# A change to a kernel

A Trainium2 kernel in raw Bass. Each change is traced through the code before it is run; then its result is given, and at the end why.

## The inputs

From the reference program:

~~~python
D_MODEL = 1024
BATCH = 1
SEQ = 256
DEPTH = 2
DEC_BATCH = 8
DEC_SEQ = 4
PAST_LEN = 2048
PAGE_SIZE = 128
W_A = D_MODEL // 2
CONV_A = 3
W_B = D_MODEL // 2
POOL_WINDOWS = (2, 4, 8, 16)
N_POOL_GROUPS = len(POOL_WINDOWS)
POOL_GROUP = W_B // N_POOL_GROUPS
POOL_BUF = max(POOL_WINDOWS) - 1
W_C = D_MODEL
LRU_HEADS = 8
LRU_HEAD_DIM = W_C // LRU_HEADS
CONV_C = 4
LRU_C = 8.0
W_D = D_MODEL // 2
CONV_D = 31
N_BRANCH = 4
IN_A = 3 * W_A
IN_B = W_B
IN_C = 2 * W_C
IN_D = 2 * W_D
IN_G = N_BRANCH * D_MODEL
OFF_B = IN_A
OFF_C = OFF_B + IN_B
OFF_D = OFF_C + IN_C
OFF_G = OFF_D + IN_D
IN_TOTAL = OFF_G + IN_G
PEER_HEADS = 8
N_KEYS = 128
N_EXPERTS = N_KEYS * N_KEYS
KEY_DIM = 128
PEER_TOPK = 16
PEER_BLOCK = 256
EPS = 1e-6
kernel_name = 'hybrid_conv_pool_rglru_conformer_peer_step'
~~~

The reference program's inputs, by name, type and shape:

~~~text
x_prompt: float32 [1, 256, 1024]
x_sample: float32 [8, 4, 1024]
state_conv_a: float32 [2, 8, 2, 512]
state_pool: float32 [2, 8, 15, 512]
state_conv_c: float32 [2, 8, 3, 1024]
state_lru_h: float32 [2, 8, 1024]
state_conv_d: float32 [2, 8, 30, 512]
norm1_g: float32 [2, 1024]
w_in: float32 [2, 1024, 9216]
b_gate: float32 [2, 4096]
conv_a_w: float32 [2, 3, 512]
pool_w: float32 [2, 4, 128, 128]
pool_scale: float32 [2, 512]
conv_c_w: float32 [2, 4, 1024]
conv_c_b: float32 [2, 1024]
lru_wa: float32 [2, 8, 128, 128]
lru_ba: float32 [2, 1024]
lru_wi: float32 [2, 8, 128, 128]
lru_bi: float32 [2, 1024]
lru_lambda: float32 [2, 1024]
conv_d_w: float32 [2, 31, 512]
conv_d_b: float32 [2, 512]
ln_d_g: float32 [2, 512]
ln_d_b: float32 [2, 512]
w_pa: float32 [2, 512, 1024]
w_pb: float32 [2, 512, 1024]
w_pc: float32 [2, 1024, 1024]
w_pd: float32 [2, 512, 1024]
w_out: float32 [2, 1024, 1024]
norm2_g: float32 [2, 1024]
peer_wq: float32 [2, 1024, 2048]
peer_keys: float32 [2, 8, 2, 128, 128]
peer_u: float32 [2, 16384, 1024]
peer_v: float32 [2, 16384, 1024]
final_g: float32 [1024]
~~~

## The kernel

This version passes the check below. Parts that the changes do not touch are left out, as marked.

~~~python
from contextlib import ExitStack
import concourse.bass as bass
from concourse import mybir
F32 = mybir.dt.float32
F32R = mybir.dt.float32r
U32 = mybir.dt.uint32
ALU = mybir.AluOpType
ACT = mybir.ActivationFunctionType
AX = mybir.AxisListType
P = 128
DM = 1024
KC = DM // P
TP, NB, TS = 256, 8, 4
T = TP + NB * TS
DEPTH = 2
EPS = 1e-6
RING = 4
W_A = W_B = W_D = DM // 2
CA = W_A // P
CC = DM // P
CONV = {"a": 3, "c": 4, "d": 31}
POOL_BUF = 15
PAD = {"a": 2, "b": POOL_BUF, "c": 3, "d": 30}
CHUNKS = {"a": CA, "b": CA, "c": CC, "d": CA}
LRU_C = 8.0
HEADS, TOPK, NKEYS = 8, 16, 128
HK = HEADS * TOPK
HC = HEADS * 2
# ... lines 29 to 38 left out
PCOL = {}
_n = 0
for _name, _w in PARAMS:
    PCOL[_name] = _n
    _n += _w
NPAR = _n
# ... lines 45 to 52 stand in the diff
FIRST, _n = {}, 0
# ... lines 54 to 59 stand in the diff
def number(name, g, s):
# ... lines 61 to 67 stand in the diff
HALF = NKEYS // 2
BATCHES = T // 4
GGROUPS = T // 8 // RING
# ... lines 71 to 76 stand in the diff
        self.eng, self.sem, self.n, self.var = eng, sem, 0, 0
    def did(self, ins):
        ins.then_inc(self.sem, 1)
        self.n += 1
    def settle(self):
        self.eng.wait_ge(self.sem, self.n + self.var)
    def restart(self):
        self.eng.wait_ge(self.sem, self.n)
        self.eng.sem_clear(self.sem)
        self.n = 0
    def loop(self, count, body, per):
        before = self.n
        with self.eng.Fori(0, count) as i:
            self.var = i * per
            body(i)
            assert self.n == before + per, (self.n - before, per)
        self.var = 0
        self.n = before + per * count
def build(nc, x_in, params_in, final_in, pool_first, ext_in, h0_in, w_in, w_pool, w_lru, w_ab, w_c, w_d, w_out,
          w_q, w_keys, w_u, w_v, x_keep, y_out, ext_out, h_out):
    with ExitStack() as ctx:
        def sem(name):
            return ctx.enter_context(nc.semaphore(name))
# ... lines 100 to 102 left out
        def place(name, offset, shape, dt=F32):
            n = 1
            for d in shape:
                n *= d
            assert offset + n <= words, name
            return nc.alloc_sbuf_tensor_at(name, [P] + list(shape), dt, offset=start + 4 * offset)
        o_x = NKEYS * T
        xh = place("xn_high", o_x, [KC, T], F32R)
        xl = place("xn_low", o_x + KC * T, [KC, T], F32R)
# ... lines 112 to 116 left out
        def keep(name, shape, dt=F32):
            n = 1
            for d in shape:
                n *= d
            at = cursor[0]
            cursor[0] += (n + 7) // 8 * 8
            return place(name, at, shape, dt)
        par = keep("par", [NPAR])
# ... lines 125 to 130 stand in the diff
        routed = keep("routed", [TILES, 3, HK])
        denom = keep("denom", [TILES * HEADS])
        selT = keep("selT", [3, T])
# ... lines 134 to 145 left out
        def over(name, slot, c, dt=F32, skip=0):
            return place(name, offs[slot] + skip * T, [c, T], dt)[:, :, :]
        d_val, d_gate, cd = over("d_val", "d_val", CA), over("d_gate", "d_gate", CA), over("cd", "cd", CA)
        ua = over("ua", "ua", 3 * CA)
        xconv, yg, rg, ig, aa = (over(n, n, CC) for n in ("xconv", "yg", "rg", "ig", "aa"))
        p_b, y_a, prod = over("p_b", "p_b", CA), over("y_a", "y_a", CA), over("prod", "prod", 4)
        y_b = over("y_b", "p_b", CA)
        wins = [place(f"win{i}", offs["d_gate"] + i * 512, [row("b")])[:, :] for i in range(2)]
        gates = over("gates", "yg", KC)
# ... lines 155 to 161 stand in the diff
                "b": (over("yb_high", "yb_high", CA, F32R), over("yb_low", "yb_low", CA, F32R)),
                "c": (over("yc_high", "aa", CC, F32R), over("yc_low", "ig", CC, F32R)),
                "d": (over("yd_high", "d_val", CA, F32R), over("yd_low", "d_gate", CA, F32R)),
                "merged": (over("merged_high", "xconv", KC, F32R), over("merged_low", "yg", KC, F32R)),
                "x": (xh[:, :, :], xl[:, :, :])}
        stat = place("stat", o_stat, [2, T])
        h_last = place("h_last", o_stat + 2 * T, [CC, 1 + NB])
        h0 = place("h0", o_stat + 2 * T + 72, [CC, NB])
        h0a = place("h0a", o_stat + 2 * T + 136, [CC, NB])
# ... lines 171 to 178 stand in the diff
        eq = place("eq", o_r + 6144, [HK * TOPK])[:, :]
        s_work = eq.rearrange("p (c i) -> p c i", c=HC)
        cand = place("cand", o_r + 8192, [HEADS, 256])
# ... lines 182 to 191 left out
        one1 = [[place(f"one1_{h}{b}", o_one[h] + b * 512, [4, P]) for b in range(2)] for h in range(2)]
        one2 = [[place(f"one2_{h}{b}", o_one[h] + (2 + b) * 512, [4, HALF]) for b in range(2)]
                for h in range(2)]
# ... lines 195 to 200 stand in the diff
        high_done, low_done = sem("high_done"), sem("low_done")
        half_done = sem("half_done")
        evacuated = sem("evacuated")
# ... lines 204 to 216 stand in the diff
            sem(n) for n in ("turned", "turned_out", "onehots", "spread", "spread_out", "peer_done", "peer_added"))
        stored, v_step, route_step = sem("stored"), sem("v_step"), sem("route_step")
# ... lines 219 to 230 left out
            return v[:, :, :, lo:lo + TS] if c is None else v[:, :, lo:lo + TS]
        def by_seq(v):
# ... lines 233 to 275 stand in the diff
                               allow_small_or_imprecise_dtypes=True)
                nc.gpsimd.memset(ident[:, :], 0.0).then_inc(setup_made, 1)
                pool.wait_ge(setup_made, 1)
                nc.gpsimd.affine_select(out=ident[:, :], in_=ident[:, :], compare_op=ALU.not_equal, fill=1.0, base=0,
                                        pattern=[[-1, P]], channel_multiplier=1).then_inc(setup_made, 1)
                pool.wait_ge(setup_made, 2)
        with nc.Fori(0, DEPTH) as layer:
            with nc.Block() as block:
                @block.sync
                def _(sp):
                    def load(name, g, s, src, free=True):
                        if free:
                            sp.wait_ge(low_done, 2 * number(name, g, s) - 2 * RING + 2)
                        width = WIDTH[name][s]
                        sp.dma_start(raw[s][:, 0:width, :], src.rearrange("p (k m) -> p k m", k=width))\
                          .then_inc(landed[s], 16)
# ... lines 292 to 314 left out
                    with sp.Fori(0, 2) as g:
                        for s in range(RING):
                            load("OUT", g, s, w_out[layer, 4 * g + s])
                    with sp.Fori(0, 4) as g:
# ... lines 319 to 326 stand in the diff
                        for s in range(RING):
                            load("VA", g, s, w_v[layer, 4 * g + s])
                    sp.wait_ge(x_saved, 16)
                    sp.wait_ge(half_done, 2 * number("VB", 2, 0))
                    sp.dma_start(x_back[:, :, :], x_keep.rearrange("p (k t) -> p k t", k=KC)).then_inc(x_loaded, 16)
# ... lines 332 to 335 left out
                def _(pool):
                    for m in "abcd":
                        last = nc.gpsimd.memset(ext[m][:, :, 0:PAD[m]], 0.0)
                    last.then_inc(padded, 1)
                    def low(grp, s, width=8):
                        for half in range(width // 4):
                            n = 2 if width == 4 else 1
                            pool.wait_ge(high_done, 8 * grp + (2 * s + half + n))
                            slot = 2 * (s % 2) + half
                            nc.gpsimd.tensor_tensor(w_low[slot][:, :, :], raw[s][:, 4 * half:4 * half + 4, :],
                                                    w_high[slot][:, :, :].bitcast(F32), ALU.subtract)\
                              .then_inc(low_done, n)
                    def full_groups(first, count):
                        with pool.Fori(0, count) as g:
                            for s in range(RING):
                                low(g + first, s)
                    def narrow_group(name, g):
                        for s in range(RING):
                            low(group(name, g), s, WIDTH[name][s])
                    full_groups(0, 5)
                    narrow_group("S", 0)
                    full_groups(FIRST["D"], 5)
# ... lines 358 to 366 stand in the diff
                    def product(out, high, low, moving, start, stop):
                        m_high, m_low = moving
                        nc.tensor.matmul(out, high, m_high, start=start, stop=False)
                        nc.tensor.matmul(out, high, m_low, start=False, stop=False)
                        return nc.tensor.matmul(out, low, m_high, start=False, stop=stop)
                    def halves(name, g, s):
                        width = WIDTH[name][s]
                        for half in range(width // 4):
                            n = 2 if width == 4 else 1
                            pe.wait_ge(low_done, 2 * number(name, g, s) + (half + n))
                            slot = 2 * (s % 2) + half
                            yield 4 * half, w_high[slot], w_low[slot], n
                    def tile(name, g, s, out, src, evac=True, first=None):
                        if evac and name != "B":
                            pe.wait_ge(evacuated, RING * g + (EVAC[name] + s - RING + 1))
                        width = WIDTH[name][s]
                        high, low = pair[src]
                        for k0, wh, wl, n in halves(name, g, s):
                            for k in range(4):
                                if first is not None:
                                    pe.wait_ge(first[0], first[1] + k0 + k + 1)
# ... lines 388 to 396 stand in the diff
                    n = 0
                    for s, src in enumerate(("p_b", "xconv", "xconv", "xconv")):
                        pe.wait_ge(pooled if s == 0 else c_conv, 1)
                        high, low = pair[src]
                        for k0, wh, wl, count in halves("S", 0, s):
                            k0 += 4 * (s == 3)
                            for k in range(4):
                                if n >= 4:
                                    pe.wait_ge(extra_out, n - 3)
                                last = product(res[4 + n % 4], wh[:, k, :], wl[:, k, :],
                                               (high[:, k0 + k, :], low[:, k0 + k, :]), True, True)
                                n += 1
                                last.then_inc(*((extra_done, 1) if k < 3 else (half_done, count)))
                    with pe.Fori(0, 2) as g:
                        for s in range(RING):
                            tile("D", g, s, res[s], "x")
                    with pe.Fori(0, 3) as g:
                        for s in range(RING):
                            tile("A", g, s, res[s], "x")
# ... lines 416 to 430 left out
                        tile("DG", 0, s, res[s], "x", evac=False)
                    pe.wait_ge(d_conv, 1)
                    for k in range(CA):
                        last = nc.tensor.matmul(res[4], ones[:, :], cd[:, k, :], start=(k == 0), stop=(k == CA - 1))
                    last.then_inc(ln_sum1, 1)
                    for s in range(RING):
                        tile("DG", 1, s, res[s], "x")
                    pe.wait_ge(ln_squared, 1)
                    for k in range(CA):
                        last = nc.tensor.matmul(res[4], ones[:, :], d_gate[:, k, :], start=(k == 0), stop=(k == CA - 1))
                    last.then_inc(ln_sum2, 1)
                    pe.wait_ge(y_ready, 4)
                    with pe.Fori(0, 2) as g:
                        for s in range(RING):
                            pe.wait_ge(gates_free, 4 * g + (3 * KC - 1 + s))
                            tile("DP", g, s, res[4 + s], "d", evac=False)
                    for s in range(RING):
# ... lines 448 to 459 stand in the diff
                        for _, wh, wl, count in halves("KEYS", 0, s):
                            for tt in range(TILES):
                                if n >= 4:
                                    pe.wait_ge(scores_out, n - 3)
                                for c in range(4):
# ... lines 465 to 467 left out
                                    last = product(out, qh, ql, (wh[:, c, :], wl[:, c, :]), True, True)
                                n += 1
                                last.then_inc(*((scores_done, 1) if tt < TILES - 1 else (half_done, count)))
# ... lines 471 to 477 stand in the diff
                        for tt in range(TILES):
                            r = TILE_ROWS[tt]
                            last = nc.tensor.transpose(bank[4 + j][:, tt * P:tt * P + r], routed[0:r, tt, j, :],
                                                       ident[0:r, 0:r])
                    last.then_inc(turned, 1)
                    def gates_of(stage, pair_number):
                        for b in range(2):
# ... lines 485 to 487 left out
                            for t in range(4):
                                last = nc.tensor.matmul(bank[6 + b][:, t * HALF:(t + 1) * HALF], one1[stage][b][:, t, :],
                                                        one2[stage][b][:, t, :], start=True, stop=True)
                            last.then_inc(spread, 1)
# ... lines 492 to 494 left out
                            tile("U", g + UGATED, s, res[s], "x")
# ... lines 496 to 500 left out
                    def va_period(n, first=False):
                        for j in range(VA_PERIOD):
                            for c0, wh, wl, signal in halves("VA", 3 * n + j // RING, j % RING):
# ... lines 504 to 508 left out
                                last.then_inc(half_done, signal)
                            gates_of(1, VA_PERIOD * n + j)
                    def vb_group(g, first=False, end=False):
                        for s in range(RING):
                            pe.wait_ge(c_low_out, RING * g + (VA_KEYS + s + 1))
                            for c0, wh, wl, signal in halves("VB", g, s):
                                for c in range(c0, c0 + 4):
                                    last = block_product(c, s, wh[:, c - c0, :], wl[:, c - c0, :],
                                                         start=(first and s == 0 and c >= VA_CHUNKS),
                                                         stop=(end and s == RING - 1 and c < VA_CHUNKS))
                                last.then_inc(half_done, signal)
                    def vc_group(g, end=False):
                        for s in range(RING):
                            for c0, wh, wl, signal in halves("VC", g, s):
                                for c in range(4):
                                    slot, odd = divmod(c0 + c, 2)
                                    if odd == 0:
                                        pe.wait_ge(c_low_out, 4 * RING * g + (NKEYS + 4 * s + slot + 1))
# ... lines 527 to 532 stand in the diff
                        va_period(n)
                    pe.wait_ge(spread_out, 2 * BATCHES + 2)
                    vb_group(0, first=True)
                    with pe.Fori(1, GROUPS["VB"] - 1) as g:
                        vb_group(g)
                    vb_group(GROUPS["VB"] - 1, end=True)
# ... lines 539 to 544 stand in the diff
                    def split(grp, s, width=8):
                        act.wait_ge(landed[s], 16 * grp + 16)
                        for half in range(width // 4):
                            if not (isinstance(grp, int) and RING * grp + s < 2):
                                act.wait_ge(half_done, 8 * grp + (2 * s + half - 3))
                            A(w_high[2 * (s % 2) + half][:, :, :], raw[s][:, 4 * half:4 * half + 4, :], ACT.Copy)\
                                .then_inc(high_done, 2 if width == 4 else 1)
                    def ahead(name, g, s, following=(8, 8)):
                        if s < 2:
                            split(group(name, g), s + 2, WIDTH[name][s + 2])
                        else:
                            split(group(name, g) + 1, s - 2, following[s - 2])
                    def step(name, g, s, out, func=ACT.Copy, following=(8, 8), signal=evacuated, **kw):
# ... lines 558 to 564 stand in the diff
                        act.dma_start(ext[m][:, :, PAD[m] + TP:PAD[m] + TP + w], ext_in[m][layer])\
                           .then_inc(ext_loaded, 16)
# ... lines 567 to 573 stand in the diff
                        ahead(name, g, s)
                        act.wait_ge(half_done, 2 * number(name, g, s) + 2)
                        A(prompt_of(ext[m], m, c), bank[s][:, 0:TP], ACT.Copy)
                        A(samples_of(ext[m], m, c), by_seq(bank[s][:, 0:T]), ACT.Copy).then_inc(evacuated, 1)
                    for s in range(RING):
                        into_ext("b", "B", 0, s, s)
                    for g in range(2):
                        for s in range(RING):
                            into_ext("c", "C", g, s, 4 * g + s)
                        if g == 0:
                            act.wait_ge(softplus_arg, 1)
                            A(lru[:, 1, :], lru[:, 0, :], ACT.Exp, scale=-1.0).then_inc(softplus_exp, 1)
                    for g in range(2):
                        for s in range(RING):
                            step("C", 2 + g, s, yg[:, 4 * g + s, :], ACT.Gelu_apprx_tanh,
                                 following=(8, 8) if g == 0 else WIDTH["S"][:2])
# ... lines 590 to 642 left out
                    for m in "bcda":
                        act.dma_start(ext_out[m][layer], ext[m][:, :, TP:TP + tail(m)]).then_inc(stored, 16)
                    act.dma_start(h_out[layer], h_last[:, :, :]).then_inc(stored, 16)
                    for s in range(RING):
                        gate_of("DG", 0, s, s)
                    act.wait_ge(ln_centred, 1)
# ... lines 649 to 655 stand in the diff
                    last.then_inc(silu_done, 1)
                    for s in range(RING):
# ... lines 658 to 680 stand in the diff
                    A(routed[:, :, 2, :], routed[:, :, 2, :], ACT.Exp).then_inc(weighed, 1)
                    act.wait_ge(x_saved, 16)
# ... lines 683 to 690 left out
                    def c_split(i, slot):
                        A(c_high[:, slot, :], acts[:, i, :], ACT.Copy).then_inc(c_high_out, 1)
                    def v_half_ahead(g, s, half):
                        grp = group("VA", g)
                        s2 = (s + 2) % RING
                        if half == 0:
                            act.wait_ge(landed[s2], 16 * grp + (16 if s < 2 else 32))
                        act.wait_ge(half_done, 2 * number("VA", g, s) + (half + 1))
                        A(w_high[2 * (s % 2) + half][:, :, :], raw[s2][:, 4 * half:4 * half + 4, :], ACT.Copy)\
                            .then_inc(high_done, 1)
# ... lines 701 to 711 left out
                    with act.Fori(0, GROUPS["VB"] - 1) as g:
                        for s in range(RING):
                            ahead("VB", g, s)
                            c_split(RING * g + (VA_KEYS + s + RING), s)
# ... lines 716 to 735 stand in the diff
                    steps = Steps(dve, v_step)
                    did, settle = steps.did, steps.settle
# ... lines 738 to 763 left out
                    def split(src, name, signal=None):
                        high, low = pair[name]
                        did(V.tensor_copy(high, src))
                        settle()
                        last = V.tensor_tensor(low, src, high.bitcast(F32), ALU.subtract)
                        if signal is None:
                            did(last)
                        else:
                            last.then_inc(signal, 1)
# ... lines 773 to 779 stand in the diff
                    for c in range(CA):
                        src, dst, valid = ext["b"][:, c, :], wins[0], 0
# ... lines 782 to 885 left out
                    dve.wait_ge(evacuated, EVAC["A"] + 12)
# ... lines 887 to 897 left out
                    V.sem_inc(d_conv, 1)
                    dve.wait_ge(ln_sum1, 1)
# ... lines 900 to 911 stand in the diff
                    def last_merge(g):
                        for s in range(RING):
                            c = 4 * g + s
                            dve.wait_ge(half_done, 2 * number("DP", g, s) + 2)
# ... lines 916 to 921 left out
                            settle()
                            V.tensor_tensor(m_low[:, c, :], prod[:, s, :], m_high[:, c, :].bitcast(F32), ALU.subtract)\
# ... lines 924 to 934 stand in the diff
                    settle()
                    with dve.Fori(0, 4) as g:
                        for s in range(RING):
                            dve.wait_ge(q_high_out, RING * g + (s + 1))
                            c = 4 * g + s
                            V.tensor_tensor(q_low[:, c, 0:T], bank[s][:, 0:T], q_high[:, c, 0:T].bitcast(F32),
                                            ALU.subtract).then_inc(evacuated, 1)
                    n = 0
                    for s in range(RING):
                        for tt in range(TILES):
                            if tt < TILES - 1:
                                dve.wait_ge(scores_done, 2 * s + tt + 1)
                            else:
                                dve.wait_ge(half_done, 2 * number("KEYS", 0, s) + 2)
# ... lines 949 to 1052 left out
                    def low_activations(n, i, slot):
                        dve.wait_ge(c_high_out, n + 1)
                        V.tensor_tensor(c_low[:, slot, :], acts[:, i, :], c_high[:, slot, :].bitcast(F32), ALU.subtract)\
                         .then_inc(c_low_out, 1)
# ... lines 1057 to 1069 left out
                    while n < VA_KEYS + RING:
                        low_activations(n, n, n % RING)
                        n += 1
# ... lines 1073 to 1102 stand in the diff
    from concourse.bass_utils import run_bass_kernel_spmd
    a = {k: np.asarray(v) for k, v in inputs.items()}
    f32 = np.float32
# ... lines 1106 to 1153 left out
    def dram(name, shape, kind):
        return nc.dram_tensor(name, shape, F32, kind=kind).ap()
# ... lines 1156 to 1159 left out
    build(nc, i["x_in"], i["params_in"], i["final_in"], i["pool_first"], {m: i[f"ext_{m}"] for m in "abcd"}, i["h0_in"],
          i["w_in_t"], i["w_pool"], i["w_lru"], i["w_ab"], i["w_c"], i["w_d"], i["w_out_t"], i["w_q"], i["w_keys"],
          i["w_u"], i["w_v"], nc.dram_tensor("x_keep", (P, KC * T), F32).ap(), y, ext_out, h_out)
# ... lines 1163 to 1173 left out
~~~

## The check

Each version is built for the chip and then run in the instruction-level simulator with its race detector on. The run must end, and the outputs must be finite and agree with the reference within bounds. A version can fail by a data race, a semaphore race, a deadlock, NaN or inf, wrong values, a read of memory that it has not written, or a refusal by the build. The simulator fills memory that was never written with NaN and refuses most reads of bytes that still belong to an earlier tile.

## Change 1, to the kernel above

~~~diff
--- before.py
+++ after.py
@@ -45,8 +45,8 @@
 SECTIONS = [("B", 1, (8, 8, 8, 8)), ("C", 4, (8, 8, 8, 8)), ("S", 1, (4, 8, 4, 4)), ("D", 2, (8, 8, 8, 8)),
             ("A", 3, (8, 8, 8, 8)), ("XB", 4, (8, 4, 8, 4)), ("XC", 4, (8, 8, 8, 8)), ("XA", 4, (8, 4, 8, 4)),
             ("DG", 2, (8, 8, 8, 8)), ("DP", 2, (4, 4, 4, 4)),
-            ("OUT", 2, (8, 8, 8, 8)), ("WQ", 4, (8, 8, 8, 8)), ("KEYS", 1, (4, 4, 4, 4)),
-            ("U", 32, (8, 8, 8, 8)), ("VA", 9, (8, 8, 8, 8)),
+            ("OUT", 2, (8, 8, 8, 8)), ("WQ", 4, (8, 8, 8, 8)), ("U0", 1, (8, 8, 8, 8)), ("KEYS", 1, (4, 4, 4, 4)),
+            ("U", 31, (8, 8, 8, 8)), ("VA", 9, (8, 8, 8, 8)),
             ("VB", 20, (8, 8, 8, 8)), ("VC", 3, (8, 8, 8, 8))]
 GROUPS = {name: groups for name, groups, _ in SECTIONS}
 WIDTH = {name: widths for name, _, widths in SECTIONS}
@@ -54,6 +54,7 @@
 for _name, _groups, _w in SECTIONS:
     FIRST[_name] = _n
     _n += _groups
+FIRST["U"], GROUPS["U"] = FIRST["U"] - 1, 32
 TOTAL = RING * _n
 def group(name, g):
     return g + FIRST[name]
@@ -61,7 +62,7 @@
     return RING * group(name, g) + s
 def landed_count(name, g):
     return 16 * group(name, g) + 16
-EVAC = {"B": 0, "C": 4, "D": 20, "A": 28, "XB": 40, "XC": 48, "XA": 56, "DG": 64, "OUT": 72, "WQ": 80, "U": 96}
+EVAC = {"B": 0, "C": 4, "D": 20, "A": 28, "XB": 40, "XC": 48, "XA": 56, "DG": 64, "OUT": 72, "WQ": 80, "U0": 96, "U": 96}
 BRANCHES = {"XB": (1, 0), "XC": (2, 1), "XA": (0, 2), "DG": (3, 3)}
 UTAIL = 18
 UGATED = UTAIL + 1
@@ -71,6 +72,7 @@
 VA_KEYS, VA_CHUNKS, VA_PERIOD = 48, 6, 12
 PERIODS = VA_KEYS * VA_CHUNKS // KC // VA_PERIOD
 PERIOD_KEYS = VA_KEYS // PERIODS
+VC_SQUARES = range(3, 3 + VA_CHUNKS)
 QCOLS = TILES * P
 class Steps:
     def __init__(self, eng, sem):
@@ -125,6 +127,7 @@
         final_g = keep("final_g", [KC])
         first_cnt = keep("first_cnt", [CA, 16])
         ones = keep("ones", [P])
+        eps = keep("eps", [1])
         iota = keep("iota", [P])
         ident = keep("ident", [P])
         iota16 = keep("iota16", [TOPK])
@@ -155,7 +158,6 @@
         acc = over("acc", "rg", KC)
         sq = over("sq", "ig", KC)
         xnf = over("xnf", "aa", KC)
-        mixed = over("mixed", "aa", KC)
         pair = {"p_b": (over("pb_high", "prod", CA, F32R), over("pb_low", "y_a", CA, F32R)),
                 "xconv": (over("xc_high", "aa", CC, F32R), over("xc_low", "ua", CC, F32R)),
                 "a": (over("ya_high", "ua", CA, F32R, CA), over("ya_low", "ua", CA, F32R, 2 * CA)),
@@ -171,8 +173,8 @@
         lru = place("lru", o_stat + 2 * T + 200, [8, CC])
         x = place("x", o_res, [KC, T])
         x_back = place("x_back", VA_KEYS * T, [KC, T])
-        q_high = place("q_hi", 0, [HC, QCOLS], F32R)
-        q_low = place("q_lo", HC * QCOLS, [HC, QCOLS], F32R)
+        q_high = place("q_hi", RING * T, [HC, QCOLS], F32R)
+        q_low = place("q_lo", RING * T + HC * QCOLS, [HC, QCOLS], F32R)
         acts = place("acts", 0, [NKEYS, T])
         o_r = UTAIL * RING * T
         s_all = place("s_all", o_r, [TILES, HC * NKEYS])
@@ -195,6 +197,7 @@
         c_high = place("c_hi", o_x + KC * T, [RING, T], F32R)
         c_low = place("c_lo", o_x + KC * T + RING * T, [RING, T], F32R)
         bank = [ctx.enter_context(nc.psum_tensor(f"bank{i}", [P, 512], F32)) for i in range(8)]
+        x_here, setup_squared = sem("x_here"), sem("setup_squared")
         setup_loaded, setup_made = sem("setup_loaded"), sem("setup_made")
         landed = [sem(f"landed{s}") for s in range(RING)]
         gates_free, lru_a = sem("gates_free"), sem("lru_a")
@@ -204,13 +207,13 @@
         x_raw, x_high, x_saved, x_loaded = (sem(n) for n in ("x_raw", "x_high", "x_saved", "x_loaded"))
         q_high_out, c_high_out, c_low_out = (sem(n) for n in ("q_high_out", "c_high_out", "c_low_out"))
         par_in, ext_loaded, padded = sem("par_in"), sem("ext_loaded"), sem("padded")
-        squared, sums, inverse, rooted, normed = (sem(n) for n in ("squared", "sums", "inverse", "rooted", "normed"))
+        squared, sums, rooted, normed = (sem(n) for n in ("squared", "sums", "rooted", "normed"))
         softplus_exp, softplus_arg, softplus_done = sem("softplus_exp"), sem("softplus_arg"), sem("softplus_done")
         d_conv, ln_sum1, ln_centred, ln_squared, ln_sum2, ln_scaled, silu_done = (
             sem(n) for n in ("d_conv", "ln_sum1", "ln_centred", "ln_squared", "ln_sum2", "ln_scaled", "silu_done"))
         pooled, extra_done, extra_out, c_conv = (sem(n) for n in ("pooled", "extra_done", "extra_out", "c_conv"))
         lru_exp, lru_ratio, lru_root, y_ready = (sem(n) for n in ("lru_exp", "lru_ratio", "lru_root", "y_ready"))
-        chunk_merged, added = sem("chunk_merged"), sem("added")
+        chunk_merged, x_ready = sem("chunk_merged"), sem("x_ready")
         scores_done, scores_out, selected, weighed, gated = (
             sem(n) for n in ("scores_done", "scores_out", "selected", "weighed", "gated"))
         turned, turned_out, onehots, spread, spread_out, peer_done, peer_added = (
@@ -233,43 +236,52 @@
             return v[:, TP:T].rearrange("p (b t) -> p b t", b=NB)
         def by_seq_all(v):
             return v[:, :, TP:T].rearrange("p c (b t) -> p c b t", b=NB)
-        def norm_square(act):
-            nc.scalar.activation(sq, x[:, :, :], ACT.Square).then_inc(squared, 1)
-        def norm_sum(pe, n):
-            pe.wait_ge(squared, n + 1)
-            for k in range(KC):
+        def norm_square(act, c):
+            nc.scalar.activation(sq[:, c, :], x[:, c, :], ACT.Square).then_inc(squared, 1)
+        def norm_sum(pe, n, first, end):
+            for k in range(first, end):
+                pe.wait_ge(squared, KC * n + k + 1)
                 last = nc.tensor.matmul(bank[4][:, 0:T], ones[:, :], sq[:, k, :], start=(k == 0), stop=(k == KC - 1))
-            last.then_inc(sums, 1)
-        def root(act, n):
-            act.wait_ge(inverse, n + 1)
-            nc.scalar.activation(stat[:, 1, :], stat[:, 0, :], ACT.Sqrt).then_inc(rooted, 1)
-        def norm_scale(dve, steps, n, roots, gain):
-            dve.wait_ge(sums, n + 1)
-            steps.did(nc.vector.tensor_scalar(stat[:, 0, :], bank[4][:, 0:T], 1.0 / DM, EPS, ALU.mult, ALU.add))
+            return last
+        def root(act, width):
+            nc.scalar.activation(stat[:, 1, :], bank[4][:, 0:T], ACT.Sqrt, bias=eps[:, :], scale=1.0 / width)\
+              .then_inc(rooted, 1)
+        def norm_scale(dve, steps, n, roots, gain, split=True):
+            dve.wait_ge(rooted, roots)
+            steps.did(nc.vector.reciprocal(stat[:, 0, :], stat[:, 1, :]))
             steps.settle()
-            nc.vector.reciprocal(stat[:, 0, :], stat[:, 0, :]).then_inc(inverse, 1)
-            dve.wait_ge(rooted, roots)
-            for k in range(KC):
-                nc.vector.scalar_tensor_tensor(xnf[:, k, :], x[:, k, :], gain[:, k:k + 1], stat[:, 1, :],
-                                               ALU.mult, ALU.mult).then_inc(x_raw, 1)
+            for k in range(KC + 1):
+                if k < KC:
+                    nc.vector.scalar_tensor_tensor(xnf[:, k, :], x[:, k, :], gain[:, k:k + 1], stat[:, 0, :],
+                                                   ALU.mult, ALU.mult).then_inc(x_raw, 1)
+                if split and k > 0:
+                    dve.wait_ge(x_high, KC * n + k)
+                    nc.vector.tensor_tensor(xl[:, k - 1, :], xnf[:, k - 1, :], xh[:, k - 1, :].bitcast(F32), ALU.subtract)\
+                      .then_inc(normed, 1)
         def norm_high(act, n):
             for k in range(KC):
                 act.wait_ge(x_raw, KC * n + k + 1)
                 nc.scalar.activation(xh[:, k, :], xnf[:, k, :], ACT.Copy).then_inc(x_high, 1)
-        def norm_low(dve, n):
-            for k in range(KC):
-                dve.wait_ge(x_high, KC * n + k + 1)
-                nc.vector.tensor_tensor(xl[:, k, :], xnf[:, k, :], xh[:, k, :].bitcast(F32), ALU.subtract)\
-                  .then_inc(normed, 1)
         with nc.Block() as block:
             @block.sync
             def _(sp):
-                sp.dma_start(x[:, :, :], x_in.rearrange("p (k t) -> p k t", k=KC)).then_inc(setup_loaded, 16)
+                sp.dma_start(x[:, :, :], x_in.rearrange("p (k t) -> p k t", k=KC)).then_inc(x_here, 16)
                 sp.dma_start(final_g[:, :], final_in).then_inc(setup_loaded, 16)
                 sp.dma_start(first_cnt[:, :, :], pool_first).then_inc(setup_loaded, 16)
-                sp.wait_ge(setup_loaded, 48)
+                sp.wait_ge(setup_loaded, 32)
+            @block.scalar
+            def _(act):
+                act.wait_ge(x_here, 16)
+                nc.scalar.activation(sq, x[:, :, :], ACT.Square).then_inc(setup_squared, 1)
+            @block.tensor
+            def _(pe):
+                pe.wait_ge(setup_made, 1)
+                pe.wait_ge(setup_squared, 1)
+                for k in range(KC):
+                    nc.tensor.matmul(bank[4][:, 0:T], ones[:, :], sq[:, k, :], start=(k == 0), stop=(k == KC - 1))
             @block.gpsimd
             def _(pool):
+                nc.gpsimd.memset(eps[:, :], EPS)
                 nc.gpsimd.memset(ones[:, :], 1.0)
                 nc.gpsimd.iota(iota[:, :], [[1, P]], base=0, channel_multiplier=0, allow_small_or_imprecise_dtypes=True)
                 nc.gpsimd.iota(iota16[:, :], [[1, TOPK]], base=0, channel_multiplier=0,
@@ -319,8 +331,10 @@
                         for s in range(RING):
                             load("WQ", g, s, w_q[layer, 4 * g + s])
                     for s in range(RING):
+                        load("U0", 0, s, w_u[layer, s])
+                    for s in range(RING):
                         load("KEYS", 0, s, w_keys[layer, s])
-                    with sp.Fori(0, GROUPS["U"]) as g:
+                    with sp.Fori(1, GROUPS["U"]) as g:
                         for s in range(RING):
                             load("U", g, s, w_u[layer, 4 * g + s])
                     with sp.Fori(0, 12) as g:
@@ -358,9 +372,9 @@
                     for name in ("XB", "XC", "XA", "DG", "DP"):
                         with pool.Fori(0, GROUPS[name]) as g:
                             narrow_group(name, g)
-                    full_groups(FIRST["OUT"], 6)
+                    full_groups(FIRST["OUT"], 7)
                     narrow_group("KEYS", 0)
-                    full_groups(FIRST["U"], 64)
+                    full_groups(FIRST["U"] + 1, 63)
                 @block.tensor
                 def _(pe):
                     res = [bank[s][:, 0:T] for s in range(8)]
@@ -388,9 +402,19 @@
                                 last = product(out, wh[:, k, :], wl[:, k, :], (high[:, k0 + k, :], low[:, k0 + k, :]),
                                                k0 + k == 0, k0 + k == width - 1)
                             last.then_inc(half_done, n)
-                    norm_sum(pe, 0)
-                    for s in range(RING):
-                        tile("B", 0, s, res[s], "x", first=(normed, 0))
+                    def first_pair(name, n):
+                        high, low = pair["x"]
+                        for (k0, wh0, wl0, _), (_, wh1, wl1, _) in zip(halves(name, 0, 0), halves(name, 0, 1)):
+                            for k in range(4):
+                                pe.wait_ge(normed, KC * n + k0 + k + 1)
+                                for s, wh, wl in ((0, wh0, wl0), (1, wh1, wl1)):
+                                    last = product(res[s], wh[:, k, :], wl[:, k, :], (high[:, k0 + k, :], low[:, k0 + k, :]),
+                                                   k0 + k == 0, k0 + k == KC - 1)
+                                    if k == 3 and (s == 0 or k0 > 0):
+                                        last.then_inc(half_done, 1 + s)
+                    first_pair("B", 0)
+                    for s in (2, 3):
+                        tile("B", 0, s, res[s], "x")
                     with pe.Fori(0, 4) as g:
                         for s in range(RING):
                             tile("C", g, s, res[s], "x")
@@ -448,12 +472,18 @@
                         tile("OUT", 0, s, res[s], "merged", first=(chunk_merged, 0))
                     for s in range(RING):
                         tile("OUT", 1, s, res[s], "merged")
-                    norm_sum(pe, 1)
-                    for s in range(RING):
-                        tile("WQ", 0, s, res[s], "x", first=(normed, KC))
+                        if s == 2:
+                            norm_sum(pe, 0, 0, 6)
+                    norm_sum(pe, 0, 6, KC).then_inc(sums, 1)
+                    pe.wait_ge(evacuated, EVAC["WQ"])
+                    first_pair("WQ", 1)
+                    for s in (2, 3):
+                        tile("WQ", 0, s, res[s], "x")
                     with pe.Fori(1, 4) as g:
                         for s in range(RING):
                             tile("WQ", g, s, res[s], "x")
+                    for s in range(RING):
+                        tile("U0", 0, s, res[s], "x")
                     pe.wait_ge(evacuated, EVAC["WQ"] + HC)
                     n = 0
                     for s in range(RING):
@@ -471,7 +501,7 @@
                     def u_group(g):
                         for s in range(RING):
                             tile("U", g, s, res[s], "x")
-                    with pe.Fori(0, UGATED) as g:
+                    with pe.Fori(1, UGATED) as g:
                         u_group(g)
                     pe.wait_ge(gated, 1)
                     for j in range(3):
@@ -527,6 +557,9 @@
                                     last = block_product(VA_CHUNKS + odd, slot, wh[:, c, :], wl[:, c, :],
                                                          stop=(end and s == RING - 1 and slot == 3))
                                 last.then_inc(half_done, signal)
+                            if end and s == RING - 2:
+                                pe.wait_ge(x_ready, VA_CHUNKS)
+                                norm_sum(pe, 1, 0, 6)
                     pe.wait_ge(evacuated, EVAC["U"] + NKEYS)
                     va_period(0, first=True)
                     with pe.Fori(1, PERIODS) as n:
@@ -539,6 +572,7 @@
                     with pe.Fori(0, GROUPS["VC"] - 1) as g:
                         vc_group(g)
                     vc_group(GROUPS["VC"] - 1, end=True)
+                    norm_sum(pe, 1, 6, KC)
                 @block.scalar
                 def _(act):
                     A = nc.scalar.activation
@@ -558,7 +592,6 @@
                         ahead(name, g, s, following)
                         act.wait_ge(half_done, 2 * number(name, g, s) + 2)
                         A(out, bank[s][:, 0:T], func, **kw).then_inc(signal, 1)
-                    norm_square(act)
                     act.dma_start(par[:, :], params_in[layer]).then_inc(par_in, 16)
                     for m in "bcda":
                         w = NB * (PAD[m] + TS)
@@ -567,7 +600,7 @@
                     act.dma_start(h0[:, :, :], h0_in[layer]).then_inc(ext_loaded, 16)
                     split(0, 0)
                     split(0, 1)
-                    root(act, 0)
+                    root(act, DM)
                     norm_high(act, 0)
                     act.wait_ge(ext_loaded, 16 * 5)
                     def into_ext(m, name, g, s, c):
@@ -649,7 +682,8 @@
                     A(d_gate, cd, ACT.Square).then_inc(ln_squared, 1)
                     for s in range(RING):
                         gate_of("DG", 1, s, 4 + s, WIDTH["DP"][:2])
-                    root(act, 1)
+                    act.wait_ge(ln_sum2, 1)
+                    root(act, W_D)
                     act.wait_ge(ln_scaled, 1)
                     for c in range(CA):
                         last = A(cd[:, c, :], cd[:, c, :], ACT.Silu, bias=pcol("ln_b", c), scale=pcol("ln_g", c))
@@ -658,23 +692,27 @@
                         ahead("DP", 0, s, WIDTH["DP"][:2])
                     for s in range(RING):
                         ahead("DP", 1, s)
-                    with act.Fori(0, 2) as g:
-                        for s in range(RING):
-                            step("OUT", g, s, mixed[:, 4 * g + s, :])
-                    act.wait_ge(added, 1)
-                    norm_square(act)
+                    for g in range(2):
+                        for s in range(RING):
+                            ahead("OUT", g, s)
+                            c = 4 * g + s
+                            act.wait_ge(evacuated, EVAC["OUT"] + c + 1)
+                            norm_square(act, c)
                     act.dma_start(x_keep.rearrange("p (k t) -> p k t", k=KC), x[:, :, :]).then_inc(x_saved, 16)
-                    root(act, 2)
+                    act.wait_ge(sums, 1)
+                    root(act, DM)
                     norm_high(act, 1)
                     act.wait_ge(stored, 16 * 5)
                     with act.Fori(0, 3) as g:
                         for s in range(RING):
                             step("WQ", g, s, q_high[:, 4 * g + s, 0:T], signal=q_high_out)
                     for s in range(RING):
-                        step("WQ", 3, s, q_high[:, 12 + s, 0:T], signal=q_high_out, following=WIDTH["KEYS"])
+                        step("WQ", 3, s, q_high[:, 12 + s, 0:T], signal=q_high_out)
+                    for s in range(RING):
+                        step("U0", 0, s, acts[:, s, :], ACT.Gelu_apprx_tanh, following=WIDTH["KEYS"][:2])
                     for s in range(RING):
                         ahead("KEYS", 0, s)
-                    with act.Fori(0, UTAIL) as g:
+                    with act.Fori(1, UTAIL) as g:
                         for s in range(RING):
                             step("U", g, s, acts[:, 4 * g + s, :], ACT.Gelu_apprx_tanh)
                     act.wait_ge(selected, TILES)
@@ -716,20 +754,21 @@
                     for s in range(RING):
                         ahead("VB", GROUPS["VB"] - 1, s)
                         c_split(s, s)
-                    with act.Fori(0, GROUPS["VC"] - 1) as g:
-                        for s in range(RING):
-                            for half in range(2):
-                                act.wait_ge(half_done, 2 * number("VC", g, s) + half + 1)
+                    for t in range(RING * GROUPS["VC"]):
+                        g, s = divmod(t, RING)
+                        for half in range(2):
+                            act.wait_ge(half_done, 2 * number("VC", g, s) + half + 1)
+                            if t < RING * GROUPS["VC"] - 1:
                                 for i in (2 * half, 2 * half + 1):
-                                    c_split(4 * RING * g + (4 * s + 4 + i), i)
-                                v_half_ahead(g + 9 + 20, s, half)
-                    for s in range(RING - 1):
-                        for half in range(2):
-                            act.wait_ge(half_done, 2 * number("VC", GROUPS["VC"] - 1, s) + half + 1)
-                            for i in (2 * half, 2 * half + 1):
-                                c_split(4 * RING * (GROUPS["VC"] - 1) + (4 * s + 4 + i), i)
-                            if s < 2:
-                                v_half_ahead(GROUPS["VC"] - 1 + 9 + 20, s, half)
+                                    c_split(4 * t + 4 + i, i)
+                            if t < RING * GROUPS["VC"] - 2:
+                                v_half_ahead(g + GROUPS["VA"] + GROUPS["VB"], s, half)
+                        if t in VC_SQUARES:
+                            act.wait_ge(x_ready, t - VC_SQUARES[0] + 1)
+                            norm_square(act, t - VC_SQUARES[0])
+                    for c in range(VA_CHUNKS, KC):
+                        act.wait_ge(x_ready, c + 1)
+                        norm_square(act, c)
                 @block.vector
                 def _(dve):
                     V = nc.vector
@@ -773,7 +812,6 @@
                     V.sem_inc(gates_free, 2)
                     dve.wait_ge(par_in, 16)
                     norm_scale(dve, steps, 0, 1, par[:, PCOL["norm1"]:PCOL["norm1"] + KC])
-                    norm_low(dve, 0)
                     dve.wait_ge(padded, 1)
                     dve.wait_ge(ext_loaded, 16 * 5)
                     dve.wait_ge(evacuated, EVAC["B"] + 4)
@@ -900,12 +938,10 @@
                     did(V.tensor_scalar(stat[:, 0, :], bank[4][:, 0:T], 1.0 / W_D, None, ALU.mult))
                     settle()
                     V.tensor_tensor(cd, cd, stat[:, 0:1, :].to_broadcast([P, CA, T]), ALU.subtract).then_inc(ln_centred, 1)
-                    dve.wait_ge(ln_sum2, 1)
-                    did(V.tensor_scalar(stat[:, 0, :], bank[4][:, 0:T], 1.0 / W_D, EPS, ALU.mult, ALU.add))
-                    settle()
-                    V.reciprocal(stat[:, 0, :], stat[:, 0, :]).then_inc(inverse, 1)
                     dve.wait_ge(rooted, 2)
-                    V.tensor_tensor(cd, cd, stat[:, 1:2, :].to_broadcast([P, CA, T]), ALU.mult).then_inc(ln_scaled, 1)
+                    did(V.reciprocal(stat[:, 0, :], stat[:, 1, :]))
+                    settle()
+                    V.tensor_tensor(cd, cd, stat[:, 0:1, :].to_broadcast([P, CA, T]), ALU.mult).then_inc(ln_scaled, 1)
                     dve.wait_ge(silu_done, 1)
                     split(cd, "d", y_ready)
                     m_high, m_low = pair["merged"]
@@ -924,11 +960,12 @@
                              .then_inc(chunk_merged, 1)
                     dve.wait_ge(evacuated, EVAC["DG"] + KC)
                     steps.loop(2, last_merge, 2 * RING)
-                    dve.wait_ge(evacuated, EVAC["OUT"] + 8)
-                    V.tensor_tensor(x[:, :, :], x[:, :, :], mixed, ALU.add).then_inc(added, 1)
-                    dve.wait_ge(added, 1)
+                    for g in range(2):
+                        for s in range(RING):
+                            dve.wait_ge(half_done, 2 * number("OUT", g, s) + 2)
+                            c = 4 * g + s
+                            V.tensor_tensor(x[:, c, :], x[:, c, :], bank[s][:, 0:T], ALU.add).then_inc(evacuated, 1)
                     norm_scale(dve, steps, 1, 3, par[:, PCOL["norm2"]:PCOL["norm2"] + KC])
-                    norm_low(dve, 1)
                     dve.wait_ge(stored, 16 * 5)
                     did(V.memset(q_high[:, :, T:QCOLS].bitcast(U32), 0))
                     did(V.memset(q_low[:, :, T:QCOLS].bitcast(U32), 0))
@@ -1073,30 +1110,32 @@
                     with dve.Fori(1, GROUPS["VB"]) as g:
                         for s in range(RING):
                             low_activations(RING * g + (VA_KEYS + s), RING * g + (VA_KEYS + s), s)
-                    with dve.Fori(0, VA_KEYS // RING) as g:
-                        for s in range(RING):
-                            low_activations(RING * g + (NKEYS + s), RING * g + s, s)
+                    def result(c):
+                        V.tensor_tensor(x[:, c, :], x_back[:, c, :], bank[c][:, 0:T], ALU.add).then_inc(x_ready, 1)
+                    for t in range(RING * GROUPS["VC"]):
+                        for slot in range(RING):
+                            low_activations(4 * t + NKEYS + slot, 4 * t + slot, slot)
+                        if t + 1 in VC_SQUARES:
+                            if t + 1 == VC_SQUARES[0]:
+                                dve.wait_ge(half_done, 2 * number("VB", GROUPS["VB"] - 1, 3) + 2)
+                                dve.wait_ge(x_loaded, 16)
+                            result(t + 1 - VC_SQUARES[0])
                     dve.wait_ge(half_done, 2 * TOTAL)
-                    dve.wait_ge(x_loaded, 16)
-                    for c in range(KC):
-                        did(V.tensor_tensor(x[:, c, :], x_back[:, c, :], bank[c][:, 0:T], ALU.add))
-                    settle()
+                    for c in range(VA_CHUNKS, KC):
+                        result(c)
+                    dve.wait_ge(x_ready, KC)
             nc.sync.sem_clear(range(first_sem.num, last_sem.num + 1))
             nc.all_engine_barrier()
         with nc.Block() as block:
             @block.scalar
             def _(act):
-                norm_square(act)
-                root(act, 0)
+                root(act, DM)
                 act.wait_ge(x_raw, KC)
                 act.dma_start(y_out.rearrange("p (k t) -> p k t", k=KC), xnf).then_inc(stored, 16)
                 act.wait_ge(stored, 16)
-            @block.tensor
-            def _(pe):
-                norm_sum(pe, 0)
             @block.vector
             def _(dve):
-                norm_scale(dve, Steps(dve, v_step), 0, 1, final_g[:, :])
+                norm_scale(dve, Steps(dve, v_step), 0, 1, final_g[:, :], split=False)
 def kernel(**inputs):
     import numpy as np
     import concourse.bacc as bacc
~~~

### Trace

1. The hunks, in order.
 - Tables: "U0" (1 group) goes in before "KEYS", "U" becomes 31 groups, then `FIRST["U"] - 1, 32`. EVAC gains `"U0": 96`. `VC_SQUARES = range(3, 9)`.
 - Buffers: `eps` is added and `mixed` removed. `q_high` and `q_low` move up by `RING * T` words.
 - Semaphores: `x_here`, `setup_squared` and `x_ready` come; `inverse` and `added` go.
 - Norm helpers: squares per chunk, sums in bank 4, `root` reads PSUM with bias `eps`, and the low split is folded into `norm_scale`.
 - Setup block: squares and sums for layer 0.
 - SP and Pool: load and split order for U0.
 - PE: `first_pair`, `norm_sum` inside OUT and VC, U0 tiles before KEYS.
 - ACT: OUT squares, LN root, U0 steps, unrolled VC loop.
 - DVE: residual add straight from PSUM, `result(c)` inside VC.
 - Final block: only root and scale.

2. Group numbering. FIRST["KEYS"] = FIRST["U0"]+1, and the second U section starts at FIRST["KEYS"]+1. After the subtraction `group("U", 1)` is FIRST["KEYS"]+1. Pool runs `full_groups(FIRST["OUT"], 7)` = 2+4+1, then KEYS, then 63 = 31+9+20+3. SP loads U0, KEYS, then U 1..31. TOTAL is unchanged. The numbering agrees.

3. Setup. PE waits `setup_made` 1, which sits on the ident memset, later on Pool than the memset of `ones`. Each Q7 core takes instructions in order and completion joins all eight, so `ones` has landed. `setup_squared` covers `sq`. The bank 4 sums carry no increment and rely on the block's end. The Trainium skill describes a drain as the safe completion point; whether this block end has one is not printed.

4. `first_pair`. Does half_done keep its meaning? The increments are: tile 0 half 0 → 1, tile 1 half 0 → none, tile 0 half 1 → 2, tile 1 half 1 → 4. `split(grp, 2)` waits 8grp+1 and 8grp+2 for slots 0 and 1, both free then. `split(grp, 3)` waits 8grp+3, met at 4. Both initial tiles are split before `root`, and the WQ pair is split by `ahead("OUT", 1, 2)` and `ahead("OUT", 1, 3)`. There is no cycle. Accumulation goes to banks 0 and 1, one open group each.

5. `norm_scale`. At k=1 DVE writes xnf 1, then waits x_high KC*n+1, which ACT gives after x_raw KC*n+1. At k=8 only the low part runs. Rooted counts are 1, 2 (LN), 3. The PSUM read with a `[P, 1]` bias is legal on ScalarE. `eps` is written in setup.

6. LN. `root(act, W_D)` follows `ln_sum2`. The reciprocal writes stat 0 after `rooted` 2. DP writes bank 4 after `y_ready` 4, which follows that read. This place closes.

7. OUT. DVE waits half_done of the tile, adds from bank[s], and increments evacuated 73..80. ACT squares chunk c at `EVAC["OUT"] + c + 1`. PE after OUT(1,2) needs squared 6. ACT's square of chunk 5 follows `ahead("OUT", 1, 1)`, which needs only OUT(1,1). The remaining two squares need OUT(1,2) and OUT(1,3), both issued before the second `norm_sum`. It closes. Every evacuation before 72 is ordered ahead by `dve.wait_ge(evacuated, EVAC["DG"] + KC)`.

8. U0 and WQ share `evacuated`. Who raises it? For WQ, DVE does: wait `q_high_out` c+1, read bank[s], write q_low, increment (81..96). For U0, ACT does: `step("U0", 0, s, acts[:, s, :], ...)` with the default `signal=evacuated`. Are these two streams ordered?
 PE's U0 tile s waits 0 + 96 + s - 3 = 93+s. The intended meaning is that DVE has finished WQ number 12+s and bank s is free.
 A possible run: DVE has done q_low 0..12, so the value is 93, and is slow on 13. PE has issued all WQ tiles and passes 93 for U0 s=0, writing bank 0. ACT does not wait on DVE for its q_high steps: `step("WQ", 3, s, ...)` waits only half_done and its weight splits. ACT finishes q_high 13, 14, 15, then enters U0 s=0. That waits half_done of the U0 tile, which PE gives. ACT increments evacuated to 94.
 PE's U0 s=1 waits 94. It is met either by DVE's q_low 13 or by ACT's U0 0. In the second case PE writes bank 1 while DVE may still read it.

9. Could something hidden in that path order them? ACT's `ahead("U0", 0, 0)` waits landed and half_done only. Pool's `low` waits high_done. PE tiles WQ 3,s need evacuated 89+s, up to 92 for s=3, so DVE's 13 to 16 remain free to lag. Only evacuated itself connects DVE to PE here. Nothing printed orders DVE's increments 94..96 before ACT's first.

10. The following wait is also affected: `pe.wait_ge(evacuated, EVAC["WQ"] + HC)` = 96 before KEYS. Four ACT increments could join it, so 96 no longer proves q_low 12..15 are written, although KEYS reads them. Before the change this wait stood before any U tile, so all sixteen DVE increments preceded ACT's first. Moving U0 ahead of it removed the order.

11. q placement. q now spans words 1152..13440, below o_r = 20736, and U0 fills words 0..1151, so the U0 writes do not overlap q. U group 1 overwrites q only after PE has done KEYS. KEYS' output lines are left out. No scores wait stood between KEYS and the old U group 0, which used banks 0..3, so banks 4..7 are implied.

12. VC. DVE `result(0..5)` runs at t=2..7, after VB's last half_done and x_loaded. PE then writes only banks 6 and 7. The bank 4 sum waits x_ready 6 and squared 9..14, given by ACT at t=3..8, before PE's t=10. Chunks 6 and 7 follow half_done 2*TOTAL. No deadlock. Whether the `sq` slot or `o_res` lies over live keys depends on offsets left out.

13. Weighing. Step 8 is a structural fault in the printed lines: one threshold, 94 (and 95, 96), can be met by increments of two unordered engines. The possible bank 1 conflict is its consequence and depends on timing. The expected first report is a semaphore race on `evacuated` around the U0 tiles. The unseen offsets and the block's end are lesser risks.

Verdict before the run: it fails with a semaphore race (chance of passing: 13 in 100).

### Result

The version failed with a semaphore race.

~~~text
SemaphoreRace: Activation (I-7410) increments semaphore 113:evacuated from 96 to 97 and is not ordered after PE (I-3558)'s wait for it >= 94, which can be met by DVE (I-9872) (incremented it to 94) and also by this update: on hardware the wait may pass after either.
~~~

## Trying a fix

Step 8 found it: semaphore 113 is `evacuated`, PE's wait for 94 is that of U0 tile 1, DVE's 94 is its evacuation of WQ's tile 13, and ACT's 96 to 97 is a U0 `step`. ACT must see DVE's 96 before its first U0 increment.

~~~diff
--- before.py
+++ after.py
@@ -710,4 +710,6 @@
                         step("WQ", 3, s, q_high[:, 12 + s, 0:T], signal=q_high_out)
                     for s in range(RING):
+                        if s == 0:
+                            act.wait_ge(evacuated, EVAC["WQ"] + HC)
                         step("U0", 0, s, acts[:, s, :], ACT.Gelu_apprx_tanh, following=WIDTH["KEYS"][:2])
                     for s in range(RING):
~~~

Only DVE can raise `evacuated` to 96, so every U0 increment now follows DVE's sixteen, and PE's waits for 94 to 96 keep their meaning, the one before KEYS included. DVE needs only `q_high_out`, which ACT has already given, so no cycle appears. U0 still runs before KEYS. The risk left is a second fault in the VC or buffer changes, whose offsets are not printed. Chance of passing: 85 in 100.

The patched version passed the check.

The run confirms the order: ACT's first U0 increment now follows DVE's sixteen, so the race is cured, and the waits of U0 and KEYS count DVE's evacuations again. The patched version was not run on a chip. The new wait stands before `ahead("U0", 0, s)`, so it also holds back the split for U0's later weights behind DVE's last `q_low` write, which the race did not require. U0 stays ahead of KEYS.

## Why change 1 failed

The message reports an increment that can meet a wait and is not ordered after it. An increment that a wait did not count is safe when it is ordered after that wait, or after the increments that the wait did count. For PE's wait for 94, ACT's first U0 increment was ordered after neither. ACT's later U0 increments follow U0 tile 1, and so that wait, but the second could meet the wait for 95 too early, and the second and third the wait for 96.

Before the change, `pe.wait_ge(evacuated, EVAC["WQ"] + HC)` stood ahead of every U tile and held ACT back until DVE had made all its increments.

The fault could also be met on a chip (not run). PE may write bank 1 while DVE reads it, which the Trainium skill's PSUM page calls a collision with wrong data.

The trace in hindsight. The verdict before the run was right. Step 8 decided it: it named threshold 94, U0 s=1, and the two engines that can meet it. Step 9 correctly excluded another ordering path.

Step 10 is false in "96 no longer proves q_low 12..15 are written": U0 s=0 waits 93 = 80 + 13 before ACT can add anything, so `q_low` 12 is written and only 13..15 are in doubt. That step's fault at the KEYS wait is real, and the patched version closes it with the same wait on ACT.

Steps 3, 11 and 12 leaned on left-out lines: the block's end, the banks of KEYS, the slot offsets. The patched version keeps those parts and passes in the simulator, which leaves the chip open.

To carry over. When tiles evacuated by another engine are moved ahead of a wait on a shared counting semaphore, check whether that wait was what kept the two engines' increments apart, and recount each threshold between them by who can meet it.
